# A change to a kernel

A Trainium2 kernel in raw Bass. Each change is traced through the code before it is run; then its result is given, and at the end why.

## The inputs

From the reference program:

~~~python
D_MODEL = 2048
BATCH = 1
SEQ = 256
DEPTH = 2
DEC_BATCH = 8
DEC_SEQ = 1
PAST_LEN = 2048
PAGE_SIZE = 128
N_A_LAYERS = DEPTH // 2
N_B_LAYERS = DEPTH - N_A_LAYERS
DN_HEAD_DIM = 128
DN_QK_HEADS = D_MODEL // 128
DN_V_HEADS = 2 * DN_QK_HEADS
DN_KEY_DIM = DN_QK_HEADS * DN_HEAD_DIM
DN_VAL_DIM = DN_V_HEADS * DN_HEAD_DIM
DN_CONV_DIM = 2 * DN_KEY_DIM + DN_VAL_DIM
DN_CONV_W = 4
DN_CHUNK = 64
DN_IN_DIM = DN_CONV_DIM + DN_VAL_DIM + 2 * DN_V_HEADS
SWA_HEAD_DIM = 64
SWA_HEADS = D_MODEL // SWA_HEAD_DIM
SWA_KV_HEADS = SWA_HEADS // 8
SWA_GROUP = SWA_HEADS // SWA_KV_HEADS
SWA_Q_DIM = SWA_HEADS * SWA_HEAD_DIM
SWA_KV_DIM = SWA_KV_HEADS * SWA_HEAD_DIM
WINDOW = 128
ATTN_SCALE = SWA_HEAD_DIM ** -0.5
REL_BUCKETS = 32
REL_MAX_DIST = 128
D_FF = -(-8 * D_MODEL // (3 * 256)) * 256
EPS = 1e-6
kernel_name = 'yoco_gated_deltanet_swa_sink_step'
_drawn_inputs = setup_inputs
def setup_inputs(seed: int = 0) -> dict:
    key = jax.random.key(seed)
    ks = jax.random.split(key, 24)
    def nrm(k, shape, scale):
        return jax.random.normal(k, shape, jnp.float32) * scale
    D = D_MODEL
    dt = jnp.exp(jax.random.uniform(ks[11], (N_A_LAYERS, DN_V_HEADS), jnp.float32,
                                    minval=math.log(1e-3), maxval=math.log(1e-1)))
    return {
        'x_prompt': nrm(ks[0], (BATCH, SEQ, D), 1.0),
        'x_sample': nrm(ks[1], (DEC_BATCH, DEC_SEQ, D), 1.0),
        'state_delta': nrm(ks[2], (N_A_LAYERS, DEC_BATCH, DN_V_HEADS, DN_HEAD_DIM, DN_HEAD_DIM), 0.05),
        'state_conv': nrm(ks[3], (N_A_LAYERS, DEC_BATCH, DN_CONV_W - 1, DN_CONV_DIM), 1.0),
        'cache_k_win': nrm(ks[4], (DEC_BATCH, WINDOW, SWA_KV_HEADS, SWA_HEAD_DIM), 1.0),
        'cache_v_win': nrm(ks[5], (DEC_BATCH, WINDOW, SWA_KV_HEADS, SWA_HEAD_DIM), 1.0),
        'norm_mix': 1.0 + nrm(ks[6], (DEPTH, D), 0.05),
        'norm_ffn': 1.0 + nrm(ks[7], (DEPTH, D), 0.05),
        'w_in_a': nrm(ks[8], (N_A_LAYERS, D, DN_IN_DIM), D ** -0.5),
        'conv_w_a': nrm(ks[9], (N_A_LAYERS, DN_CONV_W, DN_CONV_DIM), DN_CONV_W ** -0.5),
        'a_log': jnp.log(jax.random.uniform(ks[10], (N_A_LAYERS, DN_V_HEADS), jnp.float32, minval=1.0, maxval=16.0)),
        'dt_bias': dt + jnp.log(-jnp.expm1(-dt)),
        'gnorm_a': 1.0 + nrm(ks[12], (N_A_LAYERS, DN_HEAD_DIM), 0.05),
        'w_out_a': nrm(ks[13], (N_A_LAYERS, DN_VAL_DIM, D), DN_VAL_DIM ** -0.5),
        'norm_kv': 1.0 + nrm(ks[14], (D,), 0.05),
        'w_kv': nrm(ks[15], (D, 2 * SWA_KV_DIM), D ** -0.5),
        'w_q_b': nrm(ks[16], (N_B_LAYERS, D, SWA_Q_DIM), D ** -0.5),
        'w_o_b': nrm(ks[17], (N_B_LAYERS, SWA_Q_DIM, D), SWA_Q_DIM ** -0.5),
        'sinks': nrm(ks[18], (N_B_LAYERS, SWA_HEADS), 0.5),
        'rel_bias': nrm(ks[19], (REL_BUCKETS, SWA_HEADS), 0.5),
        'w_gate_up': nrm(ks[20], (DEPTH, D, 2 * D_FF), D ** -0.5),
        'w_down': nrm(ks[21], (DEPTH, D_FF, D), D_FF ** -0.5),
        'norm_final': 1.0 + nrm(ks[22], (D,), 0.05),
    }
def setup_inputs(seed=0):
    import zlib
    import numpy as np
    out = dict(_drawn_inputs(seed))
    spreads = {}
    factors = {'sinks': 6.522}
    for name, (base, spread) in spreads.items():
        noise = np.random.default_rng([zlib.crc32(name.encode()), seed]).standard_normal(out[name].shape)
        drawn = base * np.exp(spread * noise) if base else spread * noise
        out[name] = __import__('jax').numpy.asarray(drawn.astype(out[name].dtype))
    for name, factor in factors.items():
        out[name] = (out[name] * factor).astype(out[name].dtype)
    return out
~~~

## The kernel

This version passes the check below. Parts that the changes do not touch are left out, as marked.

~~~python
from contextlib import ExitStack
import concourse.bass as bass
import numpy as np
from concourse import mybir
ALU = mybir.AluOpType
ACT = mybir.ActivationFunctionType
AX = mybir.AxisListType
F32 = mybir.dt.float32
F32R = mybir.dt.float32r
ds = bass.ds
P = 128
HP = P // 2
QP = P // 4
EPS = 1e-6
CHUNK = 128
RAW = 4
ELEMS = 1024
# ... lines 18 to 36 stand in the diff
    c = np.concatenate([c, h], axis=1)
    dist = 2 * WINDOW - 1 - np.arange(3 * WINDOW)
    exact = BUCKETS // 2
    far = exact + (np.log(np.maximum(dist, exact).astype(np.float32) / exact)
                   / np.log(np.float32(WINDOW / exact)) * (BUCKETS - exact)).astype(np.int32)
    bucket = np.where(dist < exact, dist, np.minimum(far, BUCKETS - 1))
# ... lines 43 to 49 stand in the diff
              w_gate_up, w_down, norm_final, masks_in, buckets_in,
              y_prompt, y_sample, delta_p, conv_p, kwin_p, vwin_p, delta_s, conv_s, kwin_s, vwin_s):
    D = x_prompt.shape[2]
    NP = x_prompt.shape[1]
    NB = x_sample.shape[0]
    T = NP + NB
    KT = D // P
    VH = state_delta.shape[2]
# ... lines 58 to 63 left out
    HD = cache_k.shape[3]
# ... lines 65 to 96 left out
    with ctx:
        def sb(name, shape, dt=F32, stack=ctx):
            return stack.enter_context(nc.sbuf_tensor(name, shape, dt))
        def sem(name):
            return ctx.enter_context(nc.semaphore(name))
        lower = [ctx.enter_context(nc.psum_tensor(f"bank{i}", [P, 512], F32)) for i in range(4)]
        upper = ctx.enter_context(nc.psum_tensor("upper", [P, 4, 512], F32))
        bank = lower + [upper[:, i, :] for i in range(4)]
        B = bank[4:]
# ... lines 106 to 116 stand in the diff
        h_lo = sb("h_lo", [P, KT, T], F32R)
        w_raw = sb("w_raw", [P, RAW, ELEMS])
        w_hi = sb("w_hi", [P, SPL, ELEMS], F32R)
        w_lo = sb("w_lo", [P, SPL, ELEMS], F32R)
        rstd = sb("rstd", [P, T])
        norm_sq = sb("norm_sq", [P, 2, T])
        norm_h = sb("norm_h", [P, 2, T])
        dl = ExitStack()
        with dl:
# ... lines 126 to 133 left out
            tab_eb = sd("tab_eb", [P, VH, 3])
            gc_rows = sd("gc_rows", [VH, NP])
            setup = ExitStack()
            with setup:
# ... lines 138 to 140 left out
                ba = su("ba", [VH, 8, T])
# ... lines 142 to 144 left out
                gb_pad = su("gb_pad", [VH, 2, P])
# ... lines 146 to 158 left out
            with tail:
                def st_(name, shape, dt=F32):
                    return sb(name, shape, dt, tail)
# ... lines 162 to 165 left out
                qk = st_("qk", [P, 2, T])
# ... lines 167 to 174 left out
                Pa = st_("Pa", [P, 4, HP])
# ... lines 176 to 180 left out
                Tm = st_("Tm", [P, 4, HP])
                Xm = st_("Xm", [P, 4, HP])
# ... lines 183 to 186 left out
                S1 = st_("S1", [P, 2, P])
                S2 = st_("S2", [P, 2, P])
# ... lines 189 to 203 stand in the diff
                sc_b = st_("sc_b", [P, 4])
                sc_n = st_("sc_n", [P, 2])
                sc_e = st_("sc_e", [P, 4])
                sc_eg = st_("sc_eg", [P, 2, NB])
# ... lines 208 to 214 stand in the diff
            a_hi = sb("a_hi", [P, FT, T], F32R, low)
            a_lo = sb("a_lo", [P, FT, T], F32R, low)
            x_res = sb("x_res", [P, KT, T], F32, low)
            f_pair = sb("f_pair", [P, 4, T], F32, low)
            f_gate, f_h = f_pair[:, 0:2, :], f_pair[:, 2:4, :]
            f_sq = sb("f_sq", [P, 4, T], F32, low)
            part = sb("part", [P, 4, T], F32, low)
            k_t = sb("k_t", [P, NB, 2, P], F32, low)
# ... lines 223 to 284 left out
        ba_dve = sem("ba_dve")
        tables_done = sem("tables_done")
# ... lines 287 to 323 left out
        qn_ready = sem("qn_ready")
        v_turned = sem("v_turned")
# ... lines 326 to 332 stand in the diff
        et_pre = sem("et_pre")
        et_exp = sem("et_exp")
# ... lines 335 to 345 left out
        seq_dve = sem("seq_dve")
        qdec_ready = sem("qdec_ready")
        prompt_state_stored = sem("prompt_state_stored")
        dec_padded = sem("dec_padded")
        dec_pe = sem("dec_pe")
        dec_act = sem("dec_act")
        dec_dve = sem("dec_dve")
        s_loaded = sem("decode_state_landed")
        s_stored = sem("decode_state_stored")
        outer_pe = sem("outer_pe")
        outer_dve = sem("outer_dve")
# ... lines 357 to 416 left out
        def bc(ap, dim, n):
            shape = list(ap.shape)
            return ap.unsqueeze(dim).broadcast_to(shape[:dim] + [n] + shape[dim:])
# ... lines 420 to 431 left out
        def tiles(pe, c, tl, part=None, cut=6, ends=None, own=False):
# ... lines 433 to 493 left out
        def root_act(act, k, bk=0):
            if k:
                nc.scalar.preload_act_table_set("natural_log_exp_and_others")
            nc.scalar.activation(rstd[:, :], bank[bk][:, 0:T], ACT.Ln, bias=bias_c[:, 0:1],
                                 scale=1.0 / D).then_inc(norm_ln, 1)
# ... lines 499 to 1078 left out
        def _(sp):
# ... lines 1080 to 1180 left out
            def bias_rows_in(g):
                after(sp, p_add, 8 * (g - 1))
                rows = bias_tiles[4 * g:4 * g + 4, :, :]
                src = bass.AP(rows.tensor, rows.offset + WINDOW - 1,
                              [[3 * WINDOW - 1, P], [P * 3 * WINDOW, 4], [1, 2 * WINDOW]])
                sp.dma_start(bias[:, g % 2, :, :], src).then_inc(bias_in, 16)
# ... lines 1187 to 1206 left out
        def _(pool):
            pool.memset(bias_c[:, 0:1], EPS).then_inc(consts_set, 1)
            pool.memset(bias_c[:, 1:2], EPS * EPS * P).then_inc(consts_set, 1)
            pool.memset(gb_pad[:, :, :], 0.0).then_inc(consts_set, 1)
            pool.dma_start(buckets[:, :], buckets_in).then_inc(at_in, 16)
# ... lines 1212 to 1218 stand in the diff
            pool.wait_ge(at_brow, 1)
            pool.dma_start(bias_rows, brow[:, :]).then_inc(at_bst, 16)
            def cached_rows(g):
                after(pool, silu_done, 2 * g)
                after(pool, dec_padded, 5 * g)
                pool.tensor_copy(cacc[:, :, NP:T], prevconv[:, ds(g, 1), :, :]).then_inc(pool_prev, 1)
            def stage(G):
                after(pool, outer_dve, 16 * G)
                pool.tensor_copy(sc_n[:, :], tab_neg[:, ds(2 * G, 2)]).then_inc(staged, 1)
                pool.tensor_copy(sc_eg[:, :, :], row_eg[:, ds(2 * G, 2), :]).then_inc(staged, 1)
                pool.tensor_copy(sc_eb[:, :, :], tab_eb[:, ds(2 * G, 2), :]).then_inc(staged, 1)
# ... lines 1230 to 1238 left out
            def first_inverse(G):
                pool.wait_ge(inv_dve, 15 * G + 1)
                pool.tensor_tensor(Um[:, 0:2, :], bc(ident_h, 1, 2), PaT[:, 0:2, :], ALU.subtract).then_inc(um_ready, 1)
                for b in range(2):
                    at, to = slice(HP * b, HP * (b + 1)), slice(HP * (1 - b), HP * (2 - b))
                    pool.wait_ge(um_ready, 3 * G + (1 + b))
                    pool.tensor_tensor(Um[to, 2:4, :], bc(ident_h[at, :], 1, 2), PaT[at, 2:4, :], ALU.subtract
                                       ).then_inc(um_ready, 1)
# ... lines 1247 to 1265 stand in the diff
                pool.wait_ge(ba_act, 7)
                pool.dma_start(gc_dram, gc_rows[:, :]).then_inc(gc_out, 16)
                pool.wait_ge(gc_out, 16)
# ... lines 1269 to 1275 stand in the diff
            def turn(g, G):
                for j in range(12):
                    if G is not None:
                        if j == 0:
                            stage(G)
                        elif j == 1:
# ... lines 1282 to 1289 stand in the diff
                            stage_gate(g)
                        elif j == 10:
# ... lines 1292 to 1299 left out
        def _(act):
            act.dma_start(ident, masks_in[:, 0:P]).then_inc(ident_in, 16)
# ... lines 1302 to 1314 left out
            for t in range(KT):
                act.wait_ge(x_turned, t + 2)
                nc.scalar.activation(x_first[:, t, 0:NP], bank[t % 4][:, 0:NP], ACT.Copy).then_inc(x_copied, 1)
# ... lines 1318 to 1352 left out
            def write_gates(n):
# ... lines 1354 to 1367 left out
                elif n == 3:
# ... lines 1369 to 1374 left out
                    nc.scalar.activation(tab_neg[:, :], bank[7][:, VH:2 * VH], ACT.Exp).then_inc(ba_act, 1)
                else:
                    act.wait_ge(ba_pe, 4)
                    nc.scalar.activation(row_eg[:, :, :], bank[6][:, 0:VH * NB], ACT.Exp).then_inc(ba_act, 1)
                    at = VH * NB
                    nc.scalar.activation(tab_eb[:, :, 0], bank[6][:, at:at + VH], ACT.Exp).then_inc(ba_act, 1)
                    nc.scalar.activation(tab_eb[:, :, 1], bank[6][:, at + VH:at + 2 * VH], ACT.Copy).then_inc(ba_act, 1)
            def unit_copy(g, u, odd):
                first = isinstance(g, int) and g == 0 and u == 0
                act.wait_ge(w_used, 5 if first else 12 * g + (C_IN + 4 * (u + 1)))
# ... lines 1385 to 1406 left out
                for t in (2 * u, 2 * u + 1):
                    nc.scalar.activation(cacc[:, t, 0:NP], craw[:, t, 0:NP], ACT.Copy,
                                         scale=convw[:, ds(g, 1), t, 0]).then_inc(conv_tap, 1)
            def silu_qk(g, G):
                act.wait_ge(conv_out, 2 * g + 1)
                if G is not None:
# ... lines 1413 to 1419 stand in the diff
                after(act, qn_ready, g)
                nc.scalar.activation(k_sq[:, :], qk[:, 1, :], ACT.Square).then_inc(sq_ready, 1)
# ... lines 1422 to 1428 stand in the diff
                act.wait_ge(unit_copied, 3 * G + 3)
                nc.scalar.activation(zs[:, :, :], zs[:, :, :], ACT.Silu).then_inc(z_done, 1)
            def silu_v(g):
                act.wait_ge(conv_out, 2 * g + 2)
                nc.scalar.activation(vv, vv, ACT.Silu).then_inc(silu_done, 1)
                nc.scalar.preload_act_table_set("natural_log_exp_and_others")
            def early(g, n):
# ... lines 1436 to 1442 left out
                elif n == 22:
# ... lines 1444 to 1446 left out
                    nc.scalar.activation(k_sq[:, :], k_sq[:, :], ACT.Exp, scale=-0.5).then_inc(rn_ready, 1)
# ... lines 1448 to 1450 left out
            def step(G, n):
# ... lines 1452 to 1463 left out
                elif n == 5:
                    act.wait_ge(inv_pe, 12 * G + 2)
                    nc.scalar.activation(twos(Pa), pair23, ACT.Copy).then_inc(inv_act, 1)
# ... lines 1467 to 1471 left out
                elif n == 7:
                    act.wait_ge(inv_pe, 12 * G + 6)
                    nc.scalar.activation(twos(Um), pair23, ACT.Copy).then_inc(inv_act, 1)
                    for b in range(2):
                        at, to = slice(HP * b, HP * (b + 1)), slice(HP * (1 - b), HP * (2 - b))
                        m = nc.scalar.activation(Us[to, :, :], pair23[at, 1, :].rearrange("p (m n) -> p m n", m=2), ACT.Copy)
                    m.then_inc(inv_act, 1)
                elif n == 12:
                    act.wait_ge(inv_pe, 12 * G + 9)
                    for b in range(2):
                        at = slice(HP * b, HP * (b + 1))
                        m = nc.scalar.activation(UF[at, :, at], Um[at, :, :], ACT.Copy)
                    m.then_inc(inv_act, 1)
                elif n == 13:
                    act.wait_ge(inv_dve, 15 * G + 13)
                    nc.scalar.activation(Um[0:HP, 0:2, :], UF[HP:P, 0:2, HP:P], ACT.Copy).then_inc(inv_act, 1)
                    after(act, on_added, G)
                    nc.scalar.activation(q_sq[:, :], qk[:, 0, :], ACT.Square, scale=float(P * EPS ** 0.5)).then_inc(q_sq_ready, 1)
                elif n == 14:
                    act.wait_ge(inv_pe, 12 * G + 12)
                    for b in range(2):
                        m = nc.scalar.activation(UF[0:HP, 2 * b:2 * b + 2, HP:P],
                                                 B[0][HP * b:HP * (b + 1), 0:P].rearrange("p (m n) -> p m n", m=2),
                                                 ACT.Copy, scale=-1.0)
                    m.then_inc(inv_act, 1)
# ... lines 1497 to 1511 stand in the diff
                    act.wait_ge(on_ss, G + 1)
                    for i in range(2):
                        nc.scalar.activation(sqn[:, i, :], B[i][:, 0:T], ACT.Ln, bias=bias_c[:, 1:2],
                                             scale=1.0 / P).then_inc(on_ln, 1)
                    act.wait_ge(on_ln, 2 * G + 2)
                    nc.scalar.activation(sqn[:, :, :], sqn[:, :, :], ACT.Exp, scale=-0.5).then_inc(on_rn, 1)
# ... lines 1518 to 1586 left out
        def _(pe):
# ... lines 1588 to 1621 left out
            def write_gates(n):
                if n == 0:
                    pe.wait_ge(ba_dve, 7)
                    pe.wait_ge(prev_copied, 3)
                    for q_, src in ((0, 6), (1, 1)):
                        for c in range(2):
                            at = (2 * q_ + c) * VH
                            m = nc.tensor.transpose(bank[4][:, at:at + VH], ba[:, src, c * P:(c + 1) * P], ident[0:VH, 0:VH])
                    m.then_inc(ba_pe, 1)
                elif n == 1:
# ... lines 1632 to 1637 left out
                    nc.tensor.matmul(bank[7][:, 0:2 * VH], incl, tok_gb[:, 0, :, :], start=True, stop=True).then_inc(ba_pe, 1)
                else:
                    pe.wait_ge(ba_dve, 10)
                    nc.tensor.matmul(bank[6][:, 0:VH * NB], ones[0:VH, :], dexp[:, :, :], start=True, stop=True)
                    for q_ in range(2):
                        at = VH * NB + q_ * VH
# ... lines 1644 to 1647 left out
            def quarter(b, half_):
                at = HP * b + QP * half_
                return slice(at, at + QP)
            def each4(out, lhsT, rhs_):
                for i in range(2):
                    for b in range(2):
                        for m_ in (i, i + 2):
                            to = block(b if m_ < 2 else 1 - b)
                            mm = nc.tensor.matmul(out[to, m_ // 2, i * HP:(i + 1) * HP], lhsT(m_, b), rhs_(m_, b),
                                                  start=True, stop=True)
                return mm
            def half(t):
# ... lines 1660 to 1670 stand in the diff
                    pe.wait_ge(qn_ready, G + 1)
                    after(pe, outer_dve, 16 * G - 4)
                    for c in range(2):
                        m = nc.tensor.matmul(B[2][:, c * 2 * P:(c + 1) * 2 * P], qk[:, 1, c * P:(c + 1) * P],
                                             qk[:, :, c * P:(c + 1) * P], start=True, stop=True)
# ... lines 1676 to 1678 left out
                    for h in range(2):
                        for c in range(2):
                            at = (2 * h + c) * P
# ... lines 1682 to 1690 left out
                elif n == 4:
# ... lines 1692 to 1694 left out
                    each4(pair01, half(PaT), half(Pa)).then_inc(inv_pe, 1)
# ... lines 1696 to 1703 left out
                elif n == 6:
                    inv(inv_act, 2)
                    inv(inv_dve, 5)
                    each4(pair23, half(PaT), half(Pa)).then_inc(inv_pe, 1)
# ... lines 1708 to 1722 left out
                elif n == 11:
                    inv(inv_dve, 11)
                    for m_ in range(4):
                        for b in range(2):
                            lo, up = quarter(b, 1), quarter(b, 0)
# ... lines 1728 to 1730 left out
                elif n == 12:
                    inv(inv_dve, 12)
                    for m_ in range(4):
                        for b in range(2):
                            lo, up = quarter(b, 1), quarter(b, 0)
# ... lines 1736 to 1738 left out
                elif n == 13:
                    inv(inv_act, 7)
                    inv(inv_dve, 14)
                    for i in range(2):
                        for b in range(2):
                            m_ = 2 * b + i
# ... lines 1745 to 1747 left out
                elif n == 14:
                    inv(inv_act, 8)
                    inv(inv_dve, 15)
                    for i in range(2):
                        for b in range(2):
                            known = UF[block(1), 2 + i, block(1)] if b else Um[block(0), i, :]
                            m = nc.tensor.matmul(B[0][block(b), i * HP:(i + 1) * HP], Xm[block(b), i, :], known,
                                                 start=True, stop=True)
                    m.then_inc(inv_pe, 1)
                elif n == 15:
                    inv(inv_act, 9)
                    for h in range(2):
                        m = nc.tensor.matmul(B[1][:, h * P:(h + 1) * P], UF[:, 2 * h, :], vtok[:, h, 0, :],
# ... lines 1761 to 1769 stand in the diff
                    for h in range(2):
                        m = nc.tensor.matmul(B[2][:, h * NP:h * NP + P], vn[:, h, :], intraT[:, 2 * h, :],
                                             start=True, stop=True)
                    m.then_inc(seq_pe, 1)
                    pe.wait_ge(seq_dve, 7 * G + 2)
                    pe.wait_ge(k_copied, G + 1)
                    nc.tensor.matmul(B[3][:, 0:2 * P], ktok[:, 0, :], vn2[:, :, :], start=True,
# ... lines 1777 to 1790 stand in the diff
                elif n == 18:
                    pe.wait_ge(seq_dve, 7 * G + 4)
                    for h in range(2):
# ... lines 1794 to 1801 stand in the diff
                    for h in range(2):
                        out = B[2][:, h * NP + P:(h + 1) * NP]
                        nc.tensor.matmul(out, S1[:, h, :], qdec[:, h, :], start=True, stop=False)
                        m = nc.tensor.matmul(out, vn[:, h, :], intraT[:, 2 * h + 1, :], start=False, stop=True)
                    m.then_inc(seq_pe, 1)
# ... lines 1807 to 1830 stand in the diff
                    for i in range(2):
                        m = nc.tensor.matmul(B[i][:, 0:T], ones, sqn[:, i, :], start=True, stop=True)
                    m.then_inc(on_ss, 1)
            def early(g, G):
                pe.wait_ge(sq_ready, 3 * g + 3)
# ... lines 1836 to 1843 stand in the diff
            def turn(g, G):
                for j in range(12):
# ... lines 1846 to 1899 left out
        def _(dve):
            tt, ts, stt = nc.vector.tensor_tensor, nc.vector.tensor_scalar, nc.vector.scalar_tensor_tensor
# ... lines 1902 to 1930 left out
            def conv_state(n):
# ... lines 1932 to 1935 left out
                else:
# ... lines 1937 to 1939 left out
                    nc.vector.tensor_reduce(prevconv[:, :, 2:4, :], pc[:, 2 * KT:CT, :, :].rearrange(
                        "p (g t) b r -> p g t b r", t=2), AX.X, ALU.add).then_inc(prev_dve, 2)
            def write_gates(n):
                if n == 0:
                    dve.wait_ge(ba_act, 1)
                    ts(ba[:, 3, :], ba[:, 0, :], 1.0, None, ALU.add).then_inc(ba_dve, 1)
                    dve.wait_ge(ba_dve, 1)
                    nc.vector.reciprocal(ba[:, 1, :], ba[:, 3, :]).then_inc(ba_dve, 1)
                    dve.wait_ge(ba_act, 3)
                    ts(ba[:, 2, :], ba[:, 2, :], hcol[:, 1:2], None, ALU.add).then_inc(ba_dve, 1)
                    dve.wait_ge(ba_dve, 3)
                    ts(ba[:, 7, :], ba[:, 2, :], 0.0, None, ALU.max).then_inc(ba_dve, 1)
                    dve.wait_ge(ba_dve, 4)
                    stt(ba[:, 4, :], ba[:, 7, :], -2.0, ba[:, 2, :], ALU.mult, ALU.add).then_inc(ba_dve, 1)
                elif n == 1:
                    dve.wait_ge(ba_act, 5)
                    tt(ba[:, 0, :], ba[:, 7, :], ba[:, 5, :], ALU.add).then_inc(ba_dve, 1)
                    dve.wait_ge(ba_dve, 6)
                    ts(ba[:, 6, :], ba[:, 0, :], hcol[:, 2:3], -1.0, ALU.mult, ALU.mult).then_inc(ba_dve, 1)
                    dve.wait_ge(ba_dve, 7)
                    eye = ident[0:VH, 0:VH].unsqueeze(2).broadcast_to([VH, VH, NB])
# ... lines 1961 to 1972 stand in the diff
                    dve.wait_ge(conv_tap, 4 * g + (2 * u + k - 1))
# ... lines 1974 to 1977 left out
                n = T if j == 3 else NP
                stt(cacc[:, t, 0:n], craw[:, t, j:j + n], convw[:, ds(g, 1), t, j], cacc[:, t, 0:n], ALU.mult, ALU.add
                    ).then_inc(conv_out if k == 7 else conv_step, 1)
            def early(g, n):
                if 10 <= n < 14:
                    m_ = n - 10
# ... lines 1984 to 1997 left out
                elif n == 19:
                    dve.wait_ge(sq_ready, 3 * g + 2)
                    tt(k_hl[:, 1, :], k_sq[:, :], k_hl[:, 0, :].bitcast(F32), ALU.subtract).then_inc(sq_ready, 1)
                elif n == 22:
                    dve.wait_ge(rn_ready, g + 1)
                    tt(qk[:, 1, :], qk[:, 1, :], k_sq[:, :], ALU.mult).then_inc(qn_ready, 1)
# ... lines 2004 to 2019 left out
            def step(G, n):
# ... lines 2021 to 2023 left out
                h2 = lambda ap: ap.rearrange("p (h n) -> p h n", h=2)
# ... lines 2025 to 2042 left out
                elif 4 <= n <= 13 and n != 9:
# ... lines 2044 to 2059 left out
                    elif n == 6:
                        got(4)
                        tt(a2(Pb[:, :, :]), b2(pair23), m22(ident_h), ALU.add).then_inc(inv_dve, 1)
# ... lines 2063 to 2068 left out
                    elif n == 10:
                        got(8)
                        tt(twos(Um), twos(Um), pair01, ALU.subtract).then_inc(inv_dve, 1)
# ... lines 2072 to 2076 left out
                    elif n == 12:
                        got(10)
                        dve.wait_ge(inv_act, 9 * G + 7)
                        for b in range(2):
                            at = HP * b
# ... lines 2082 to 2084 left out
                        nc.vector.transpose(Tm[QP:HP, :, 0:QP], UF[0:QP, :, QP:HP]).then_inc(inv_dve, 1)
# ... lines 2086 to 2089 left out
                elif n in (15, 18):
# ... lines 2091 to 2093 left out
                    col = lambda s: s[:, c::2].unsqueeze(2).broadcast_to([P, 2, P])
                    tt(vn[:, :, :], h2(B[1 - c][:, 0:2 * P]), col(sc_b), ALU.mult).then_inc(seq_dve, 1)
# ... lines 2096 to 2129 stand in the diff
                        m = stt(S2[:, h, :], S1[:, h, :], egR[:, h, P - 1:P], B[3][:, h * P:(h + 1) * P],
# ... lines 2131 to 2143 stand in the diff
                        dve.wait_ge(q_sq_ready, G + 1)
                        tt(sqn[:, :, :], sqn[:, :, :], bc(q_sq[:, :], 1, 2), ALU.add).then_inc(on_added, 1)
# ... lines 2146 to 2428 left out
    masks, buckets = shape_constants()
# ... lines 2430 to 2445 left out
~~~

## The check

Each version is built for the chip and then run in the instruction-level simulator with its race detector on. The run must end, and the outputs must be finite and agree with the reference within bounds. A version can fail by a data race, a semaphore race, a deadlock, NaN or inf, wrong values, a read of memory that it has not written, or a refusal by the build. The simulator fills memory that was never written with NaN and refuses most reads of bytes that still belong to an earlier tile. The race detector takes semaphore waits and drains, with what follows from them, as order. Queue order serves between TensorE's matmuls and transposes, except in the row-tile case below; on another engine it does not order a compute instruction's write after an earlier compute instruction's read, whatever the distance. It also counts as data races, when nothing orders them, two engines on one PSUM bank and 32-partition quadrant, reads included; two matmuls from different row tiles of one tiling mode into one bank and quadrant; and two Pool instructions in which different Q7 cores both read or both write the same 16 partitions, the cores being counted from each operand's start partition. A wait on an engine's compute instruction covers its earlier compute instructions. Most reads of SBUF or PSUM bytes last written under another tensor's name are refused, padding included.

## Change 1, to the kernel above

~~~diff
--- before.py
+++ after.py
@@ -18,19 +18,17 @@
 WINDOW = 128
 BUCKETS = 32
 MASKED = -1e30
-NCONST = 5
+NCONST = 4
 NHALF = 4
 SEL = 8
+NSEL = 2 * SEL + 8
 def shape_constants():
     i = np.arange(P)
     row, col = i[:, None], i[None, :]
     up = row < col
     same = lambda m: row // m == col // m
     level = lambda m: same(2 * m) & ~same(m) & up
-    tile, b = row // 32, row % 8
-    here = (b % 4 == tile) & (row % 32 < 16)
-    gather = here & np.where(row % 32 < 8, (col < 96) & (col % 32 == b), col == 96 + b)
-    blocks = [row == col, row <= col, up, row >= 0, gather]
+    blocks = [row == col, row <= col, up, row >= 0]
     c = np.concatenate([b.astype(np.float32) * np.ones((P, P), np.float32) for b in blocks], axis=1)
     halves = [row == col, up & same(16), level(16).T, level(32)]
     h = np.concatenate([np.concatenate([b[0:64, 0:64], b[64:P, 64:P]]).astype(np.float32) for b in halves], axis=1)
@@ -43,7 +41,14 @@
     valid = (dist >= 0) & (dist < WINDOW)
     onehot = ((bucket[None, :] == np.arange(BUCKETS)[:, None]) & valid).astype(np.float32)
     floor = np.where(valid, 0.0, MASKED).astype(np.float32)[None, :] * np.ones((BUCKETS, 1), np.float32)
-    c = np.concatenate([c, (row % 32 == np.arange(SEL)[None, :]).astype(np.float32)], axis=1)
+    y = row % 32
+    part, r = np.where(y < SEL, y // 2, -1), y % 2
+    token = row // 32 + 4 * r == np.arange(SEL)[None, :]
+    first = [np.where(r == k, (part == 0) * 1.0 - (part == 1) + (part == 2), 0.0) for k in range(2)]
+    rest = [1.0 * ((r == k) & (part == 1)) for k in range(2)]
+    c = np.concatenate([c, token & (part == 0), token & (part == 3), *first, *rest,
+                        1.0 * ((part == 0) | (part == 1)) - (part == 2), part == 2, part == 3, part != 3
+                        ], axis=1).astype(np.float32)
     return np.ascontiguousarray(c), np.ascontiguousarray(np.concatenate([onehot, floor], axis=1))
 def yoco_step(nc, x_prompt, x_sample, state_delta, state_conv, cache_k, cache_v, norm_mix, norm_ffn,
               w_in, conv_w, a_log, dt_bias, gnorm, w_out, norm_kv, w_kv, w_q, w_o, sinks, rel_bias,
@@ -106,11 +111,14 @@
         pair01, pair23 = upper[:, 0:2, 0:P], upper[:, 2:4, 0:P]
         def twos(t):
             return t[:, :, :].rearrange("p (a m) n -> p a (m n)", a=2)
-        masks = sb("masks", [P, NCONST * P + NHALF * HP + SEL])
-        ident, incl, strict, ones, gather = (masks[:, i * P:(i + 1) * P] for i in range(NCONST))
+        masks = sb("masks", [P, NCONST * P + NHALF * HP + NSEL])
+        ident, incl, strict, ones = (masks[:, i * P:(i + 1) * P] for i in range(NCONST))
         ident_h, base_h, lvl16_h, lvl32_h = (
             masks[:, NCONST * P + i * HP:NCONST * P + (i + 1) * HP] for i in range(NHALF))
-        sel8 = masks[:, NCONST * P + NHALF * HP:NCONST * P + NHALF * HP + NB]
+        sel = masks[:, NCONST * P + NHALF * HP:]
+        key_sel, query_sel = sel[:, 0:NB], sel[:, NB:2 * NB]
+        k_first, k_rest = ([sel[:, 2 * NB + 2 * i + r:2 * NB + 2 * i + r + 1] for r in range(2)] for i in range(2))
+        d_first, d_rest, is_query, not_query = (sel[:, 2 * NB + 4 + i:2 * NB + 5 + i] for i in range(4))
         gains = sb("gains", [P, 6 * KT + 1])
         bias_c = sb("bias_c", [P, 2])
         h_hi = sb("h_hi", [P, KT, T], F32R)
@@ -189,15 +197,14 @@
                 s_dec = st_("s_dec", [P, 2, NB, P])
                 strow = st_("strow", [4 * (3 + NB), P])
                 crow = st_("crow", [P, 4, 3 + NB])
-                kmask = st_("kmask", [96, NB, P], F32R)
-                dec_dr = st_("dec_dr", [96, 2, P], F32R)
-                kq_diag = st_("kq_diag", [P, NB * 33])
-                kq_rows = st_("kq_rows", [P, 2, P])
+                kmask = st_("kmask", [P, 2, P], F32R)
+                dec_dr = st_("dec_dr", [P, 2, P], F32R)
+                kq_diag = st_("kq_diag", [P, 2 * (P + 1)])
                 q_sq = st_("q_sq", [P, T])
                 ones_r = st_("ones_r", [P, P], F32R)
                 floor = st_("floor", [P, P])
                 k_hl = st_("k_hl", [P, 2, T], F32R)
-                kv_pad = st_("kv_pad", [P, 3, 96])
+                kv_pad = st_("kv_pad", [P, 3, P])
                 dec_qk = st_("dec_qk", [P, NB])
                 dec_sel = st_("dec_sel", [P, 2, NB])
                 sc_g = st_("sc_g", [P, 4])
@@ -208,7 +215,7 @@
                 sc_eb = st_("sc_eb", [P, 2, 3])
                 sqn, oT, rhs, UF, Fm = norm_sq, norm_h, vn, NT, Xm
                 vv = cacc[:, 2:4, :]
-                dec_kd = Pa[0:96, 0:2, :].rearrange("p a n -> p (a n)").bitcast(F32R)
+                dec_k = Pa[:, 0:2, :].rearrange("p a n -> p (a n)")
                 dec_d = Pb[:, :, :].rearrange("p (h a) n -> p h (a n)", h=2)
         low = ExitStack()
         with low:
@@ -326,7 +333,6 @@
         v_copied = sem("v_copied")
         k_turned = sem("k_turned")
         k_copied = sem("k_copied")
-        kmask_ready = sem("kmask_ready")
         gc_out = sem("gc_out")
         gc_landed = sem("gc_landed")
         gc_first = sem("gc_first")
@@ -1212,7 +1218,7 @@
             pool.dma_start(relb[:, :], rel_bias).then_inc(at_in, 16)
             pool.wait_ge(x_copied, KT + 1)
             pool.memset(craw[:, :, 0:3], 0.0).then_inc(pads_set, 1)
-            for t in (kq_diag[:, :], kv_pad[:, :, :], dec_qk[:, :]):
+            for t in (kq_diag[:, :], kv_pad[:, :, :]):
                 pool.memset(t, 0.0).then_inc(pads_set, 1)
             pool.wait_ge(norm_lo, KT // 2)
             pool.dma_start(x_spill, x_first[:, :, :].rearrange("p t n -> p (t n)")).then_inc(x_spilled, 16)
@@ -1247,19 +1253,19 @@
                 pool.wait_ge(um_ready, 3 * G + 3)
             def decode_pads(G):
                 pool.wait_ge(qn_ready, G + 1)
-                diag = kq_diag[:, :].rearrange("p (b c) -> p b c", c=33)
-                thrice = kv_pad[:, :, :].rearrange("p m (g c) -> p m g c", c=32)[:, :, :, 0:NB]
+                diag = kq_diag[:, :].rearrange("p (r x) -> p r x", r=2)[:, :, 0:P].rearrange("p r (c y) -> p r c y", c=4)
+                thrice = lambda m: kv_pad[:, m, :].rearrange("p (c y) -> p c y", c=4)[:, :, 0:6].rearrange(
+                    "p c (k r) -> p c k r", r=2)
+                rc = lambda t: t.rearrange("p (r c) -> p r c", r=2)
+                three = lambda t: t.rearrange("p (r c) -> p c r", r=2).unsqueeze(2).broadcast_to([P, 4, 3, 2])
                 k, q = qk[:, 1, NP:T], qk[:, 0, NP:T]
-                pool.tensor_tensor(diag[:, :, 0], k, ones[:, 0:NB], ALU.mult).then_inc(dec_padded, 1)
-                pool.tensor_copy(diag[:, :, NB], q).then_inc(dec_padded, 1)
-                pool.tensor_copy(thrice[:, 0, :, :], bc(k, 1, 3)).then_inc(dec_padded, 1)
+                pool.tensor_tensor(diag[:, :, :, 0:6:2], rc(k).unsqueeze(3).broadcast_to([P, 2, 4, 3]),
+                                   ones[:, 0:3 * NB].rearrange("p (r c k) -> p r c k", r=2, c=4), ALU.mult
+                                   ).then_inc(dec_padded, 1)
+                pool.tensor_copy(diag[:, :, :, 6], rc(q)).then_inc(dec_padded, 1)
+                pool.tensor_copy(thrice(0), three(k)).then_inc(dec_padded, 1)
                 for h in range(2):
-                    pool.tensor_copy(thrice[:, 1 + h, :, :], bc(vv[:, h, NP:T], 1, 3)).then_inc(dec_padded, 1)
-            def decode_keys(G):
-                pool.wait_ge(dec_dve, 11 * G + 2)
-                pool.tensor_tensor(kmask[:, :, :], bc(dec_kd.bitcast(F32), 1, NB),
-                                   sel8[0:96, :].unsqueeze(2).broadcast_to([96, NB, P]),
-                                   ALU.mult).then_inc(kmask_ready, 1)
+                    pool.tensor_copy(thrice(1 + h), three(vv[:, h, NP:T])).then_inc(dec_padded, 1)
             def first_turn():
                 pool.wait_ge(prev_dve, 4)
                 cached_rows(0)
@@ -1269,7 +1275,7 @@
                 pool.dma_start(gcb[:, :, :], gc_dram[0:2, :].unsqueeze(0).broadcast_to([P, 2, NP])).then_inc(gc_first, 16)
                 pool.wait_ge(x_spilled, 16)
                 pool.wait_ge(at_bst, 16)
-                pool.wait_ge(tables_done, 2)
+                pool.wait_ge(tables_done, 3)
                 stage_gate(0)
                 strict_beta(0)
                 pool.dma_start(conv_s[0, :, 0:2, :], state_conv[0, :, 1:3, :]).then_inc(stored, 16)
@@ -1282,8 +1288,6 @@
                             first_inverse(G)
                         elif j == 2:
                             decode_pads(G)
-                        elif j == 8:
-                            decode_keys(G)
                     if g is not None:
                         if j == 3:
                             cached_rows(g)
@@ -1413,7 +1417,7 @@
                     act.wait_ge(seq_pe, 7 * G + 4)
                     act.wait_ge(qdec_ready, G + 1)
                     act.wait_ge(dec_padded, 5 * G + 5)
-                    act.wait_ge(dec_pe, 4 * G + 1)
+                    act.wait_ge(dec_pe, 3 * G + 1)
                 nc.scalar.activation(qk[:, :, :], cacc[:, 0:2, :], ACT.Silu).then_inc(silu_done, 1)
             def square_qk(g):
                 act.wait_ge(silu_done, 2 * g + 1)
@@ -1422,7 +1426,7 @@
                 act.wait_ge(sq_ready, 3 * g + 1)
                 nc.scalar.activation(k_hl[:, 0, :], k_sq[:, :], ACT.Copy).then_inc(sq_ready, 1)
             def decode_out(G):
-                act.wait_ge(dec_pe, 4 * G + 4)
+                act.wait_ge(dec_pe, 3 * G + 3)
                 nc.scalar.activation(oT[:, :, NP:T], B[1][:, 0:2 * NB].rearrange("p (h b) -> p h b", h=2),
                                      ACT.Copy).then_inc(dec_act, 1)
             def silu_z(G):
@@ -1497,15 +1501,20 @@
                 elif n == 16:
                     act.wait_ge(seq_pe, 7 * G + 3)
                     nc.scalar.activation(S1[:, :, :], B[3][:, 0:2 * P], ACT.Copy).then_inc(seq_act, 1)
+                elif n == 17:
+                    act.wait_ge(dec_dve, 9 * G + 1)
+                    for r in range(2):
+                        m = nc.scalar.activation(kmask[:, r, :], dec_k, ACT.Copy, scale=k_first[r])
+                    m.then_inc(dec_act, 1)
                 elif n == 19:
-                    act.wait_ge(dec_dve, 11 * G + 7)
-                    nc.scalar.activation(dec_dr[:, :, :], dec_d[0:96, :, :], ACT.Copy).then_inc(dec_act, 1)
+                    act.wait_ge(dec_dve, 9 * G + 7)
+                    nc.scalar.activation(dec_dr[:, :, :], dec_d, ACT.Copy, scale=d_first).then_inc(dec_act, 1)
                     act.wait_ge(seq_pe, 7 * G + 6)
                     nc.scalar.activation(oT[:, :, 0:NP], B[2][:, :].rearrange("p (h n) -> p h n", h=2),
                                          ACT.Copy).then_inc(seq_act, 1)
                 elif n == 20:
                     act.wait_ge(seq_act, 2 * G + 2)
-                    act.wait_ge(dec_act, 2 * G + 2)
+                    act.wait_ge(dec_act, 3 * G + 3)
                     after(act, on_scaled, G)
                     nc.scalar.activation(sqn[:, :, :], oT[:, :, :], ACT.Square).then_inc(on_sq, 1)
                 elif n == 23:
@@ -1660,11 +1669,6 @@
                 return lambda m_, b: t[block(b), m_, :]
             def full(t):
                 return lambda m_, b: t[block(b), m_, block(b)]
-            def outer(i):
-                for bb in range(2):
-                    mm = nc.tensor.matmul(B[2 + i % 2][:, bb * 2 * P:(bb + 1) * 2 * P], kmask[:, 2 * i + bb, :],
-                                          dec_dr[:, :, :], start=True, stop=True)
-                return mm
             def step(G, n):
                 inv = lambda s, k: pe.wait_ge(s, (9 if s is inv_act else 15) * G + k)
                 if n == 1:
@@ -1761,9 +1765,9 @@
                                              start=True, stop=True)
                     m.then_inc(seq_pe, 1)
                     pe.wait_ge(dec_padded, 5 * G + 5)
-                    for i in range(3):
-                        nc.tensor.transpose(B[0][0:96, i * P:(i + 1) * P], kv_pad[:, i, :], ident)
-                    nc.tensor.matmul(B[0][0:96, 3 * P:3 * P + NB], kv_pad[:, 0, :], qk[:, 0, NP:T], start=True,
+                    for i, m_ in enumerate((1, 2, 0)):
+                        nc.tensor.transpose(B[0][:, i * P:(i + 1) * P], kv_pad[:, m_, :], ident)
+                    nc.tensor.matmul(B[0][:, 3 * P:3 * P + NB], kv_pad[:, 0, :], qk[:, 0, NP:T], start=True,
                                      stop=True).then_inc(dec_pe, 1)
                 elif n == 16:
                     pe.wait_ge(seq_dve, 7 * G + 1)
@@ -1777,14 +1781,14 @@
                                      stop=True).then_inc(seq_pe, 1)
                 elif n == 17:
                     pe.wait_ge(seq_act, 2 * G + 1)
-                    pe.wait_ge(dec_dve, 11 * G + 4)
+                    pe.wait_ge(dec_dve, 9 * G + 3)
                     nc.tensor.matmul(B[0][:, 0:2 * P], qk[:, 1, P:2 * P], S1[:, :, :], start=True,
                                      stop=True).then_inc(seq_pe, 1)
                     pe.wait_ge(s_loaded, 32 * G + 32)
                     for r in range(2):
                         for c in range(4):
-                            b = 4 * r + c
-                            m = nc.tensor.matmul(B[1][32 * c:32 * c + 32, 0:2 * P], kq_diag[:, 32 * b:32 * b + 32],
+                            b, at = 4 * r + c, P * r + 32 * c
+                            m = nc.tensor.matmul(B[1][32 * c:32 * c + 32, 0:2 * P], kq_diag[:, at:at + 32],
                                                  s_dec[:, :, b, :], start=(r == 0), stop=(r == 1),
                                                  tile_position=(0, 32 * c))
                     m.then_inc(dec_pe, 1)
@@ -1794,8 +1798,6 @@
                         m = nc.tensor.matmul(B[0][:, h * P:(h + 1) * P], UF[:, 2 * h + 1, :], rhs[:, h, :],
                                              start=True, stop=True)
                     m.then_inc(seq_pe, 1)
-                    pe.wait_ge(dec_dve, 11 * G + 5)
-                    nc.tensor.matmul(B[1][:, 0:2 * P], gather, kq_rows[:, :, :], start=True, stop=True).then_inc(dec_pe, 1)
                 elif n == 19:
                     pe.wait_ge(seq_dve, 7 * G + 5)
                     pe.wait_ge(qdec_ready, G + 1)
@@ -1807,24 +1809,25 @@
                     pe.wait_ge(seq_dve, 7 * G + 6)
                     nc.tensor.matmul(B[3][:, 0:2 * P], ktok[:, 1, :], vn2[:, :, :], start=True,
                                      stop=True).then_inc(seq_pe, 1)
-                    pe.wait_ge(dec_dve, 11 * G + 10)
+                    pe.wait_ge(dec_dve, 9 * G + 7)
                     for h in range(2):
                         m = nc.tensor.matmul(B[1][:, h * NB:(h + 1) * NB], dec_d[:, h, :], dec_sel[:, h, :],
                                              start=True, stop=True)
                     m.then_inc(dec_pe, 1)
                 elif n == 21:
-                    pe.wait_ge(kmask_ready, G + 1)
-                    pe.wait_ge(dec_dve, 11 * G + 11)
+                    pe.wait_ge(dec_dve, 9 * G + 9)
                     pe.wait_ge(seq_act, 2 * G + 2)
-                    outer(0).then_inc(outer_pe, 1)
+                    pe.wait_ge(dec_act, 3 * G + 3)
                     pe.wait_ge(seq_dve, 7 * G + 7)
-                    outer(1).then_inc(outer_pe, 1)
-                elif n == 22:
-                    pe.wait_ge(outer_dve, 16 * G + 4)
-                    outer(2).then_inc(outer_pe, 1)
+                    for r in range(2):
+                        for c in range(4):
+                            at = slice(32 * c, 32 * c + 32)
+                            m = nc.tensor.matmul(B[c][:, r * 2 * P:(r + 1) * 2 * P], kmask[at, r, :], dec_dr[at, :, :],
+                                                 start=True, stop=True, tile_position=(32 * c, 0))
+                            if r:
+                                m.then_inc(outer_pe, 1)
                 elif n == 23:
                     pe.wait_ge(outer_dve, 16 * G + 8)
-                    outer(3).then_inc(outer_pe, 1)
                     pe.wait_ge(on_sq, G + 1)
                     pe.wait_ge(rn_ln, min(G + 1, GROUPS - 1) + 1)
                     pe.wait_ge(on_added, G + 1)
@@ -1836,8 +1839,7 @@
                 if G is None:
                     pe.wait_ge(aux_copied, 3)
                 if G is not None:
-                    pe.wait_ge(dec_act, 2 * G + 2)
-                    pe.wait_ge(seq_dve, 7 * G + 5)
+                    pe.wait_ge(outer_dve, 16 * G + 4)
                 nc.tensor.matmul(B[0][:, 0:T], ones_r[:, :], k_hl[:, 0, :], start=True, stop=False)
                 nc.tensor.matmul(B[0][:, 0:T], ones_r[:, :], k_hl[:, 1, :], start=False, stop=True
                                  ).then_inc(ss_ready, 1)
@@ -1961,12 +1963,15 @@
                     tt(dexp[:, :, :], bc(ba[:, 6, NP:T], 1, VH), eye, ALU.mult).then_inc(ba_dve, 1)
                     dve.wait_ge(consts_set, 3)
                     for q_, src in ((0, 6), (1, 1)):
-                        nc.vector.tensor_copy(gb_pad[:, q_, :].rearrange("p (g c) -> p g c", c=32)[:, :, 0:NB],
-                                              bc(ba[:, src, NP:T], 1, 4)).then_inc(ba_dve, 1)
+                        nc.vector.tensor_copy(gb_pad[:, q_, :].rearrange("p (c y) -> p c y", c=4)[:, :, 0:NB].rearrange(
+                            "p c (k r) -> p c k r", r=2), ba[:, src, NP:T].rearrange("p (r c) -> p c r", r=2).unsqueeze(
+                            2).broadcast_to([VH, 4, 4, 2])).then_inc(ba_dve, 1)
                 else:
                     dve.wait_ge(ba_act, 13)
                     ts(tab_neg[:, :], tab_neg[:, :], -1.0, None, ALU.mult).then_inc(tables_done, 1)
                     stt(tab_eb[:, :, 2], tab_eb[:, :, 0], -1.0, tab_eb[:, :, 1], ALU.mult, ALU.mult).then_inc(tables_done, 1)
+                    dve.wait_ge(tables_done, 2)
+                    ts(tab_eb[:, :, 2], tab_eb[:, :, 2], not_query, is_query, ALU.mult, ALU.add).then_inc(tables_done, 1)
             def conv(g, u, k):
                 j, t = k // 2, 2 * u + k % 2
                 if j == 1:
@@ -2096,34 +2101,34 @@
                     dve.wait_ge(seq_dve, 7 * G + k)
                     tt(vn2[:, :, :], vn[:, :, :], col(sc_e), ALU.mult).then_inc(seq_dve, 1)
                     if n == 18:
-                        dve.wait_ge(dec_pe, 4 * G + 3)
-                        dve.wait_ge(dec_dve, 11 * G + 4)
-                        for h in range(2):
-                            stt(dec_d[0:96, h, :], B[1][0:96, h * P:(h + 1) * P], sc_eb[0:96, h, 2:3], dec_d[0:96, h, :],
-                                ALU.mult, ALU.add).then_inc(dec_dve, 1)
-                        nc.vector.tensor_copy(dec_d[96:P, :, :], h2(B[1][96:P, 0:2 * P])).then_inc(dec_dve, 1)
-                        for h in range(2):
-                            stt(dec_sel[:, h, :], ident[:, 96:96 + NB], sc_eb[:, h, 0:1], dec_qk[:, :], ALU.mult,
-                                ALU.add).then_inc(dec_dve, 1)
+                        dve.wait_ge(dec_act, 3 * G + 1)
+                        for r in range(2):
+                            m = stt(kmask[:, r, :], dec_k, k_rest[r], kmask[:, r, :].bitcast(F32),
+                                    ALU.mult, ALU.add)
+                        m.then_inc(dec_dve, 1)
                 elif n == 16:
-                    dve.wait_ge(dec_pe, 4 * G + 1)
-                    nc.vector.tensor_copy(dec_kd, B[0][0:96, 0:P]).then_inc(dec_dve, 1)
-                    dve.wait_ge(dec_dve, 11 * G + 1)
-                    tt(dec_kd[64:96], B[0][64:96, 0:P], dec_kd[64:96].bitcast(F32), ALU.subtract).then_inc(dec_dve, 1)
-                    tt(dec_d[0:96, :, :], h2(B[0][0:96, P:3 * P]), sc_eb[0:96, :, 1].unsqueeze(2).broadcast_to([96, 2, P]),
+                    dve.wait_ge(dec_pe, 3 * G + 1)
+                    nc.vector.tensor_copy(dec_k, B[0][:, 2 * P:3 * P]).then_inc(dec_dve, 1)
+                    tt(dec_d, h2(B[0][:, 0:2 * P]), sc_eb[:, :, 1].unsqueeze(2).broadcast_to([P, 2, P]),
                        ALU.mult).then_inc(dec_dve, 1)
-                    tt(dec_qk[0:96, :], B[0][0:96, 3 * P:3 * P + NB], ident[0:96, 0:NB], ALU.mult).then_inc(dec_dve, 1)
+                    tt(dec_qk[:, :], B[0][:, 3 * P:3 * P + NB], key_sel, ALU.mult).then_inc(dec_dve, 1)
                 elif n == 17:
                     dve.wait_ge(seq_pe, 7 * G + 4)
                     for h in range(2):
                         stt(rhs[:, h, :], B[0][:, h * P:(h + 1) * P], sc_n[:, h:h + 1], vtok[:, h, 1, :],
                             ALU.mult, ALU.add).then_inc(seq_dve, 1)
-                    dve.wait_ge(dec_pe, 4 * G + 2)
-                    nc.vector.tensor_copy(kq_rows[:, :, :], h2(B[1][:, 0:2 * P])).then_inc(dec_dve, 1)
+                    dve.wait_ge(dec_dve, 9 * G + 3)
+                    for h in range(2):
+                        stt(dec_sel[:, h, :], query_sel, sc_eb[:, h, 0:1], dec_qk[:, :], ALU.mult, ALU.add
+                            ).then_inc(dec_dve, 1)
+                    dve.wait_ge(dec_pe, 3 * G + 2)
+                    for h in range(2):
+                        stt(dec_d[:, h, :], B[1][:, h * P:(h + 1) * P], sc_eb[:, h, 2:3], dec_d[:, h, :],
+                            ALU.mult, ALU.add).then_inc(dec_dve, 1)
                 elif n == 19:
-                    dve.wait_ge(dec_act, 2 * G + 1)
-                    mid = dec_dr[32:64]
-                    tt(mid, dec_d[32:64, :, :], mid.bitcast(F32), ALU.subtract).then_inc(dec_dve, 1)
+                    dve.wait_ge(dec_act, 3 * G + 2)
+                    stt(dec_dr[:, :, :], dec_d, d_rest, dec_dr[:, :, :].bitcast(F32), ALU.mult, ALU.add
+                        ).then_inc(dec_dve, 1)
                     dve.wait_ge(seq_pe, 7 * G + 7)
                     after(dve, prompt_state_stored, 16 * G)
                     for h in range(2):
@@ -2131,13 +2136,12 @@
                                 ALU.mult, ALU.add)
                     m.then_inc(seq_dve, 1)
                 elif n in (21, 22, 23):
-                    for i in ((0, 1), (2,), (3,))[n - 21]:
-                        dve.wait_ge(outer_pe, 4 * G + (i + 1))
-                        for bb in range(2):
+                    for c in ((0, 1), (2,), (3,))[n - 21]:
+                        dve.wait_ge(outer_pe, 4 * G + (c + 1))
+                        for r in range(2):
                             for h in range(2):
-                                s = s_dec[:, h, 2 * i + bb, :]
-                                at = (2 * bb + h) * P
-                                stt(s, s, sc_eg[:, h, 2 * i + bb:2 * i + bb + 1], B[2 + i % 2][:, at:at + P],
+                                b, at = 4 * r + c, (2 * r + h) * P
+                                stt(s_dec[:, h, b, :], s_dec[:, h, b, :], sc_eg[:, h, b:b + 1], B[c][:, at:at + P],
                                     ALU.mult, ALU.add).then_inc(outer_dve, 1)
                     if n == 21:
                         dve.wait_ge(on_sq, G + 1)
~~~

### Trace

1. Hunks in order.
- Constants: `gather` dropped, `NCONST` 4, `NSEL` 24 selector columns; `masks` resized, new `[P,1]` selectors.
- `kmask` [P,2,P], `dec_dr` [P,2,P], `kq_diag` [P,258], `kv_pad` [P,3,P]; `kq_rows` gone; `dec_k` aliases `Pa`.
- Pool: `kmask_ready` and `decode_keys` removed; memset of `dec_qk` removed (`pads_set`); `decode_pads` rewritten; `tables_done` wait 3.
- ACT: `dec_pe` stride 3, `dec_act` stride 3, new step 17 writing `kmask`.
- PE: `outer` replaced by eight row-tiled matmuls into B[0..3] at n=21; gather matmul removed; `early` waits on `outer_dve`.
- DVE: `gb_pad` layout, third `tables_done`, `dec_dve` stride 9, B[c] read.

2. Counts per G. `dec_dve`: n16 gives 1–3, n17 gives 4–7, n18 gives 8, n19 gives 9; stride 9 agrees. `dec_pe`: n15, n17, n19, three. `dec_act`: step 17, step 19, `decode_out`, three. `outer_pe`: `if r` fires for c=0..3, four. `outer_dve`: 4×2×2=16. `dec_padded`: 1+1+1+2=5. G=0, 1, 15 give `dec_dve` totals 9, 18, 144.

3. `pads_set`. The Pool loop drops from three memsets to two, so the total goes from 1+3=4 to 1+2=3. No hunk alters a wait on `pads_set`. Does a waiter ask for 4? The waiters are left out. A wait for 1 would suffice for `craw`, and the pads are next written on Pool. This stays open. `dec_qk` is now written on all 128 partitions at DVE n16, before its read after `dec_dve, 9*G+3`.

4. Shapes and values. `sel` has 8+8+2+2+4=24 columns. For row 32c+y with y<8: part=y//2, r=y%2, token 4r+c.
- `kq_diag`: block r starts at 129r. k goes to 129r+32c+{0,2,4}, q to +6. PE reads `128r+32c`, so local columns are r+{0,2,4} and 6+r, matching y=2·part+r. The last read, r=1, c=3, covers 224..255, below 258. Column 128, read as y=0 at r=1, c=0, stays memset zero.
- The two r matmuls fill disjoint rows of each quadrant of B[1]; start at r=0 in column tile c touches quadrant c only.
- `kmask`: part 0 round(k), part 1 −round(k)+k, part 2 round(k). `dec_dr`: parts 0, 1 round(d), part 2 −round(d)+d. The sum is hi·hi+lo·hi+hi·lo, the intended split product.
- Query rows: `tab_eb[...,2]` becomes 1, and `kv_pad` columns 6, 7 are zero, so `dec_d` there is q·S, scaled by `query_sel·eg`.
- Rows y≥8: `gb_pad` is memset zero, so values are finite and masked out. The arithmetic is consistent.

5. Orders around decode tensors.
- ACT 17 reads `dec_k` after `dec_dve, 9*G+1`. It overwrites `kmask` read by PE n21 of G−1: DVE n16 waited `dec_pe, 3*G+1`, a later PE instruction, which covers it.
- PE n17 overwrites B[0] after `dec_dve, 9*G+3`, all three n16 reads. Closed.
- DVE n18 rewrites `kmask` after `dec_act, 3*G+1`; DVE n19 waits `3*G+2`. `dec_k` is read by ACT 17 and DVE n18 at separated times.
- PE n19 writes B[1] after `dec_dve, 9*G+7`, the last DVE read of that bank. Closed.
- `tables_done, 2` precedes the in-place `ts`; Pool waits 3.

6. PE n21, banks on entry. B[0] was last read by DVE n18 (`seq_dve` 5, covered by 7), B[1] by `decode_out` (`dec_act, 3*G+3`), B[2] by ACT n19 (`seq_act, 2*G+2`), B[3] by DVE n19 (`seq_dve, 7*G+7`). `decode_out` waits only on PE n19; its call site is left out, but ACT n20 already waits for it.

7. Row tiles at n21. Tile c writes bank B[c] only; r=0 and r=1 share a tile. Among the eight no bank has two row tiles. The Trainium skill, PSUM — Partial Sum Buffer, says that different row tiles may not access the same bank at the same time; this separation satisfies that. `outer_pe` 4G+c+1 fires on r=1 of tile c, after which no later n21 matmul touches B[c]. Earlier and later full-array matmuls into those banks are of another tiling mode and stand behind semaphore chains through readers anyway.

8. Legality of those matmuls. Operands are float32r, K=32, M=128, N=256, `tile_position=(32*c, 0)`, operands starting at partition 32c, matching the rule in the Trainium skill, TensorE: Matmul & The Clock Gate. Row 96 is listed among valid positions. On float32r with row tiling the Trainium skill does not say; this is an open build risk. The F32R writes by ACT with a scale pointer and by `stt` are new for `kmask` and `dec_dr`; `dec_k` is now written as F32 into `Pa`, an F32 tile. `diag[:, :, :, 0:6:2]` has three free dims.

9. B[0] and B[1] now hold outer products read by DVE n21 (`outer_dve` 16G+1..8). Who writes them next?
- `early` writes B[0] after `outer_dve, 16*G+4`, the c=0 reads. For this to terminate it must come after PE n21, where `outer_pe` is raised; `turn` is left out. Its old wait on `dec_act, 2*G+2` places it after n19, so n20 or later. If it stood between n19 and n21, PE would hang. ACT `early` n==22 does the Exp, which fits a PE `early` near 21–22, without fixing it.
- The removed wait `dec_act` concerned B[1]; `seq_dve, 7*G+5` is implied by n21.
- PE n23 writes B[0], B[1] after `outer_dve, 16*G+8` and `rn_ln`, the ACT read of B[0]. That ACT read follows `ss_ready`, hence DVE's c=0 reads. Closed.

10. B[2] and B[3], read by DVE n22 (9..12) and n23 (13..16). PE n22 is removed with its wait of +4, which guarded only its own write. Next turn, n1 writes B[2] after `outer_dve, 16*G-4`, which is 16(G−1)+12, the c=2 reads. Before the change i=2 also sat in B[2] and i=3 in B[3], so counts and banks for 9..16 are unchanged; the next writers of B[3] are left out. The one difference is that B[2] and B[3] are filled at n21 and held longer; printed PE code writes neither between n21 and n23. Other PE work in the turn, such as the k and v transposes, is left out, and its banks cannot be traced.

11. `Pa` reuse. ACT n5 of G+1 writes `Pa` after `inv_pe`, behind PE n21, behind `dec_dve` 9, covering DVE's read. ACT's own read at step 17 is covered through `dec_act` waits on PE. SBUF shrinks overall: `kmask` falls from 4096 to 1024 bytes.

12. Weighing. No printed line yields a certain fault: counts agree, values trace right, each bank handover has its wait. The riskiest new access is the n21 write over B[0..3], closed by `dec_act, 3*G+3`, `seq_dve, 7*G+7` and `seq_act, 2*G+2`, and on exit by `outer_dve, 16*G+4` and `+8`. Open risks rest on unseen lines or builder behaviour: refusal of row-tiled float32r matmuls, the `pads_set` total, the position of `early`, hidden bank users. The forecast is a pass, with modest confidence.

Verdict before the run: it passes the check (chance of passing: 57 in 100).

### Result

The version passed the check. It also gave the right result on a Trainium2 chip.

## Why change 1 passed

A near version failed with a data race:

~~~text
PsumBankConflict: PSUM bank conflict (core 0): DVE READ(upper) and the earlier Activation READ(upper) both use PSUM bank 4, partitions 0-31, and nothing orders them: the earlier instruction is Activation instruction #127 and engine DVE is only synchronized with Activation instructions through #125.
Prior Instruction I-3779 : ACT Activation wait:S[dec_pe]>=1 out=[dt.float32@Pa_set:[[256, 128], [1, 128]]] in=[dt.float32@upper_set+256:[[2048, 128], [1, 128]], 0, 1, 0] func=ActivationFunctionType.Copy  update:S[dec_act]++1
[cut]
~~~

From that version to this one (the hunks that bear on the fault; 7 others are left out):

~~~diff
--- before.py
+++ after.py
@@ -1500,15 +1500,13 @@
                     m.then_inc(inv_act, 1)
                 elif n == 16:
-                    act.wait_ge(dec_pe, 3 * G + 1)
-                    nc.scalar.activation(dec_k, B[0][:, 2 * P:3 * P], ACT.Copy).then_inc(dec_act, 1)
                     act.wait_ge(seq_pe, 7 * G + 3)
                     nc.scalar.activation(S1[:, :, :], B[3][:, 0:2 * P], ACT.Copy).then_inc(seq_act, 1)
                 elif n == 17:
-                    act.wait_ge(dec_act, 4 * G + 1)
+                    act.wait_ge(dec_dve, 9 * G + 1)
                     for r in range(2):
                         m = nc.scalar.activation(kmask[:, r, :], dec_k, ACT.Copy, scale=k_first[r])
                     m.then_inc(dec_act, 1)
                 elif n == 19:
-                    act.wait_ge(dec_dve, 8 * G + 6)
+                    act.wait_ge(dec_dve, 9 * G + 7)
                     nc.scalar.activation(dec_dr[:, :, :], dec_d, ACT.Copy, scale=d_first).then_inc(dec_act, 1)
                     act.wait_ge(seq_pe, 7 * G + 6)
@@ -2112,4 +2109,5 @@
                 elif n == 16:
                     dve.wait_ge(dec_pe, 3 * G + 1)
+                    nc.vector.tensor_copy(dec_k, B[0][:, 2 * P:3 * P]).then_inc(dec_dve, 1)
                     tt(dec_d, h2(B[0][:, 0:2 * P]), sc_eb[:, :, 1].unsqueeze(2).broadcast_to([P, 2, P]),
                        ALU.mult).then_inc(dec_dve, 1)
~~~

PE n15 packs three results into `B[0]`, which is `upper[:, 0, :]`, bank 4: v in columns 0–255, k in 256–383 and k·q in 384–391. One `dec_pe` increment announces all three.

This version reads all three on DVE behind `dve.wait_ge(dec_pe, 3 * G + 1)`, starting with `nc.vector.tensor_copy(dec_k, B[0][:, 2 * P:3 * P])`. ACT takes k from SBUF after `act.wait_ge(dec_dve, 9 * G + 1)`. ACT's earlier read of `B[0]` at n14 is ordered through PE's `inv(inv_act, 9)` at n15.

The near version made that copy on ACT: `nc.scalar.activation(dec_k, B[0][:, 2 * P:3 * P], ACT.Copy)`, behind the same `dec_pe` value. This is I-3779: wait `dec_pe>=1`, input `upper_set+256`, output `Pa_set`. DVE, released by the same increment, read the bank with no wait that covers this ACT read: the message orders DVE after Activation only through #125, and the read is #127. The DVE instruction is not printed; it is likely `tt(dec_d, h2(B[0][:, 0:2 * P]), ...)`.

The deciding rule is in the Trainium skill, PSUM — Partial Sum Buffer: two engines on one bank and quadrant collide, read against read included, even on disjoint columns. The message agrees with that page. The near version on a chip: not run.

The trace in hindsight. Step 5 held the deciding fact, "all three n16 reads" counted on `dec_dve`, but used it only against PE's overwrite. It never asked whether a second engine read `B[0]` there. Step 12 ranked the n21 writes as riskiest, while the near version broke at the n16 reads.

Steps 3, 6, 9 and 10 rested on left-out lines: the `pads_set` waiters, the call site of `decode_out`, the position of `early`, and hidden bank users. Step 8 left the build of row-tiled float32r matmuls open. The pass settles all of these, and the chip run gave the right result with those matmuls.

To carry over. When one PE increment announces several results packed in one PSUM bank, list the engine of every reader. Readers on ScalarE and VectorE in the same quadrant need a wait between them, even on disjoint columns.
